# A change to a kernel

A Trainium2 kernel in Tile for eight cores. Each change is traced through the code before it is run; then its result is given, and at the end why.

## The inputs

From the reference program:

~~~python
D_MODEL = 1024
BATCH = 1
SEQ = 1024
DEPTH = 1
LRU_WIDTH = D_MODEL
LRU_HEADS = 8
LRU_HEAD_DIM = LRU_WIDTH // LRU_HEADS
LRU_C = 8.0
CONV_WIDTH = 4
DN_HEADS = 8
DN_HEAD_K = 128
DN_HEAD_V = 128
DN_KEY_DIM = DN_HEADS * DN_HEAD_K
DN_VALUE_DIM = DN_HEADS * DN_HEAD_V
DN_CONV_DIM = 2 * DN_KEY_DIM + DN_VALUE_DIM
CHUNK = 64
D_MIX = LRU_WIDTH + DN_VALUE_DIM
D_IN = 2 * LRU_WIDTH + DN_CONV_DIM + DN_VALUE_DIM + 2 * DN_HEADS
SPLITS = [LRU_WIDTH, 2 * LRU_WIDTH, 2 * LRU_WIDTH + DN_CONV_DIM,
          2 * LRU_WIDTH + DN_CONV_DIM + DN_VALUE_DIM,
          2 * LRU_WIDTH + DN_CONV_DIM + DN_VALUE_DIM + DN_HEADS]
EPS = 1e-6
kernel_name = "hymba_rglru_gated_deltanet_trunk"
_drawn_inputs = setup_float32
def setup_float32(seed: int = 0) -> dict:
    key = jax.random.key(0)
    ks = jax.random.split(key, 20)
    nrm = jax.random.normal
    L = DEPTH
    x = nrm(ks[0], (BATCH, SEQ, D_MODEL), jnp.float32)
    norm_w = 1.0 + 0.01 * nrm(ks[1], (L, D_MODEL), jnp.float32)
    w_in = nrm(ks[2], (L, D_MODEL, D_IN), jnp.float32) * D_MODEL ** -0.5
    lru_conv_w = nrm(ks[3], (L, CONV_WIDTH, LRU_WIDTH), jnp.float32) * CONV_WIDTH ** -0.5
    lru_conv_b = 0.01 * nrm(ks[4], (L, LRU_WIDTH), jnp.float32)
    lru_wa = nrm(ks[5], (L, LRU_HEADS, LRU_HEAD_DIM, LRU_HEAD_DIM), jnp.float32) * LRU_HEAD_DIM ** -0.5
    lru_ba = 0.01 * nrm(ks[6], (L, LRU_WIDTH), jnp.float32)
    lru_wx = nrm(ks[7], (L, LRU_HEADS, LRU_HEAD_DIM, LRU_HEAD_DIM), jnp.float32) * LRU_HEAD_DIM ** -0.5
    lru_bx = 0.01 * nrm(ks[8], (L, LRU_WIDTH), jnp.float32)
    a0 = jax.random.uniform(ks[9], (L, LRU_WIDTH), jnp.float32, 0.9, 0.999)
    s = a0 ** (1.0 / LRU_C)
    lru_lambda = jnp.log(s) - jnp.log1p(-s)
    lru_norm_w = 1.0 + 0.01 * nrm(ks[10], (L, LRU_WIDTH), jnp.float32)
    dn_conv_w = nrm(ks[11], (L, CONV_WIDTH, DN_CONV_DIM), jnp.float32) * CONV_WIDTH ** -0.5
    dn_A_log = jnp.log(jax.random.uniform(ks[12], (L, DN_HEADS), jnp.float32, 1.0, 16.0))
    dt = jnp.exp(jax.random.uniform(ks[13], (L, DN_HEADS), jnp.float32,
                                    float(np.log(1e-3)), float(np.log(1e-1))))
    dn_dt_bias = dt + jnp.log(-jnp.expm1(-dt))
    dn_norm_w = 1.0 + 0.01 * nrm(ks[14], (L, DN_HEAD_V), jnp.float32)
    w_out = nrm(ks[15], (L, D_MIX, D_MODEL), jnp.float32) * D_MIX ** -0.5
    final_norm_w = 1.0 + 0.01 * nrm(ks[16], (D_MODEL,), jnp.float32)
    return {"x": x, "norm_w": norm_w, "w_in": w_in, "lru_conv_w": lru_conv_w,
            "lru_conv_b": lru_conv_b, "lru_wa": lru_wa, "lru_ba": lru_ba, "lru_wx": lru_wx,
            "lru_bx": lru_bx, "lru_lambda": lru_lambda, "lru_norm_w": lru_norm_w,
            "dn_conv_w": dn_conv_w, "dn_A_log": dn_A_log, "dn_dt_bias": dn_dt_bias,
            "dn_norm_w": dn_norm_w, "w_out": w_out, "final_norm_w": final_norm_w}
def setup_float32(seed=0):
    import zlib
    import numpy as np
    out = dict(_drawn_inputs(seed))
    spreads = {}
    factors = {'norm_w': 18.871,
     'lru_ba': 64.0,
     'lru_bx': 61.613,
     'lru_norm_w': 200.0,
     'dn_norm_w': 200.0,
     'final_norm_w': 184.742,
     'lru_conv_b': 26.392}
    for name, (base, spread) in spreads.items():
        noise = np.random.default_rng([zlib.crc32(name.encode()), seed]).standard_normal(out[name].shape)
        drawn = base * np.exp(spread * noise) if base else spread * noise
        out[name] = __import__('jax').numpy.asarray(drawn.astype(out[name].dtype))
    for name, factor in factors.items():
        out[name] = (out[name] * factor).astype(out[name].dtype)
    return out
def setup_inputs():
    return {k: jnp.asarray(v).astype(jnp.bfloat16) for k, v in setup_float32(0).items()}
~~~

## The kernel

This version passes the check below.

~~~python
import math
import concourse.bass as bass
from concourse import mybir
BF = mybir.dt.bfloat16
F32 = mybir.dt.float32
A = mybir.AluOpType
AF = mybir.ActivationFunctionType
ET = mybir.EngineType
GRP = [list(range(8))]
CORES = ("core_a", "core_b", "hbm")
NOSYNC = mybir.DependencyInfo(mybir.DependencyClass.NoSync, mybir.DependencyReason.DATA)
SYNC = mybir.DependencyInfo(mybir.DependencyClass.Sync, mybir.DependencyReason.DATA)
def input_shard_spec():
    return {
        "lru_conv_w": (None, None, CORES),
        "lru_conv_b": (None, CORES),
        "lru_wa": (None, CORES, None, None),
        "lru_ba": (None, CORES),
        "lru_wx": (None, CORES, None, None),
        "lru_bx": (None, CORES),
        "lru_lambda": (None, CORES),
        "lru_norm_w": (None, CORES),
        "dn_A_log": (None, CORES),
        "dn_dt_bias": (None, CORES),
    }
def kernel(tc, ins, outs):
    nc = tc.nc
    V, S, T, G = nc.vector, nc.scalar, nc.tensor, nc.gpsimd
    pid = nc.partition_id()
    x = ins["x"][0]
    wv = ins["w_in"][0].rearrange("(k p) c -> p k c", p=128)
    wg = wv[:, :, 0:6144].rearrange("p k (g c) -> p k g c", g=6)
    out = outs[0][0]
    SETS = ["natural_log_exp_and_others", "exp_and_others", "silu_and_others", "natural_log_exp_and_others", "silu_and_others", "natural_log_exp_and_others"]
    phases = {i: [] for i in range(6)}
    def order(i, ph):
        for q in phases.get(ph, []):
            tc.add_manual_dep(i.ins, q.ins.name, NOSYNC, reason="table order")
    def table(ph):
        pre = S.preload_act_table_set(SETS[ph])
        order(pre, ph - 1)
        if ph:
            phases[ph - 1].append(pre)
    def act(ph, **kw):
        i = S.activation(**kw)
        if ph is not None:
            order(i, ph - 1)
            phases[ph].append(i)
        return i
    with (
        tc.sbuf_pool(name="sb", bufs=1) as sb,
        tc.psum_pool(name="pp", bufs=4) as pp,
        tc.psum_pool(name="pc", bufs=4) as pc_,
        nc.allow_non_contiguous_dma(reason="small parameter columns"),
        tc.manual_schedule(engines={ET.PE, ET.Activation, ET.DVE}),
    ):
        def ps(dt=F32, n=512):
            return pp.tile([128, n], dt, name="ps", tag="ps")
        def psc(dt=F32, n=512):
            return pc_.tile([128, n], dt, name="psc", tag="psc")
        def t_(shape, dt, name, tag=None):
            return sb.tile(shape, dt, name=name, tag=tag or name)
        def H(h, n=512):
            return slice(h * n, h * n + n)
        def c4(t):
            return t.rearrange("p (c t) -> p c t", t=128)
        table(0)
        xTp = [t_([128, 2, 1024], BF, "xT%d" % k, ("thr", "thi", "tu", "a2")[k]) for k in range(4)]
        xT = [xTp[k // 2][:, k % 2] for k in range(8)]
        for k in range(8):
            nc.sync.dma_start_transpose(out=xT[k], in_=x[:, k * 128:k * 128 + 128])
        wt = [t_([128, 8, 128], BF, "w%d" % g) for g in range(6)]
        def loadw(g, eng):
            return eng.dma_start(out=wt[g][:], in_=wg[:, :, g, bass.ds(pid * 128, 128)])
        nwc = t_([128, 8], BF, "nwc")
        wba = t_([128, 8, 16], BF, "wba")
        prw = t_([128, 128], BF, "prw")
        prm = t_([128, 2], BF, "prm")
        loadw(3, S)
        loadw(2, S)
        S.dma_start(out=wba[:], in_=wv[:, :, 6144:6160])
        G.dma_start(out=nwc[:], in_=ins["norm_w"][0].rearrange("(k p) -> p k", p=128))
        V.memset(prw[:], 0.0)
        ident = t_([128, 128], BF, "ident")
        G.memset(ident[:], 1.0)
        def sel(t, pattern, op, base, cm):
            G.affine_select(out=t, in_=t, pattern=pattern, compare_op=op, fill=0.0, base=base, channel_multiplier=cm)
        sel(ident[:], [[1, 128]], A.is_equal, 0, -1)
        ones = t_([128, 512], BF, "ones")
        V.memset(ones[:], 1.0)
        o1k = t_([128, 128], BF, "o1k")
        V.memset(o1k[:], 1.0 / 1024)
        cst = t_([128, 4], F32, "cst")
        V.memset(cst[:, 0:1], 1e-6)
        V.memset(cst[:, 1:2], 1.28e-10)
        V.memset(cst[:, 2:3], 1e-18)
        V.memset(cst[:, 3:4], math.log(0.5))
        ones32 = t_([128, 128], F32, "ones32")
        V.memset(ones32[:], 1.0)
        o128 = t_([128, 128], BF, "o128")
        V.memset(o128[:], 1.0 / 128)
        inv = t_([128, 64, 128], BF, "inv", "every")
        zt = [None] + [inv[:, 8 * (l - 1):8 * l] for l in range(1, 7)]
        X = inv[:, 48:56]
        XT = inv[:, 56:64]
        for l in range(1, 7):
            V.tensor_copy(out=zt[l], in_=ident[:].unsqueeze(1).to_broadcast([128, 8, 128]))
        for g in (1, 0, 2):
            G.dma_start(out=prw[10 + 4 * g:14 + 4 * g, :], in_=ins["dn_conv_w"][0][:, bass.ds(pid * 128 + g * 1024, 128)])
        for j, nm in enumerate(("dn_A_log", "dn_dt_bias")):
            G.dma_start(out=prm[:, j:j + 1], in_=ins[nm][0:1, 0:1].to_broadcast([128, 1]))
        G.dma_start(out=prw[0:4, :], in_=ins["lru_conv_w"][0])
        for r, nm in ((7, "lru_lambda"), (5, "lru_ba"), (6, "lru_bx"), (4, "lru_conv_b"), (8, "lru_norm_w"), (9, "dn_norm_w")):
            G.dma_start(out=prw[r:r + 1, :], in_=ins[nm][:, :])
        tri32 = t_([128, 128], F32, "tri32")
        G.memset(tri32[:], 1.0)
        sel(tri32[:], [[1, 128]], A.is_ge, 0, -1)
        mk2 = t_([128, 2, 128], BF, "mk2")
        G.memset(mk2[:], 1.0)
        sel(mk2[:, 0], [[1, 128]], A.is_gt, 0, -1)
        sel(mk2[:, 1], [[1, 128]], A.is_ge, 0, -1)
        lvm = t_([128, 7, 128], BF, "lvm")
        for l in range(7):
            b = 1 << l
            n = 64 // b
            m = lvm[:, l].rearrange("p (n o) -> p n o", o=2 * b)
            G.memset(lvm[:, l], 0.0)
            G.memset(m[:, :, b:2 * b], -1.0)
            sel(m, [[-2 * b, n], [0, 2 * b]], A.is_ge, 0, 1)
            sel(m, [[2 * b, n], [0, 2 * b]], A.is_ge, b - 1, -1)
        for g in (0, 4, 1, 5):
            loadw(g, nc.sync)
        xo = t_([128, 1024], BF, "xo")
        nc.sync.dma_start(out=xo[:], in_=x[bass.ds(pid * 128, 128), :])
        wa = t_([128, 2, 128], BF, "wa")
        nc.sync.dma_start(out=wa[:, 0], in_=ins["lru_wa"][0, 0])
        nc.sync.dma_start(out=wa[:, 1], in_=ins["lru_wx"][0, 0])
        wo = t_([128, 16, 1024], BF, "wo")
        wov = ins["w_out"][0].rearrange("(k p) d -> p k d", p=128)
        for i in range(4):
            nc.sync.dma_start(out=wo[:, 4 * i:4 * i + 4], in_=wov[:, 4 * i:4 * i + 4])
        fw = t_([128, 1024], BF, "fw")
        nc.sync.dma_start(out=fw[:], in_=ins["final_norm_w"][:].partition_broadcast(128))
        pending = []
        def later(fn):
            pending.append(fn)
        def flush(n=None):
            while pending:
                pending.pop(0)()
        queue = []
        def F(n):
            for _ in range(n):
                due, pending[:] = list(pending), []
                if queue:
                    try:
                        next(queue[0])
                    except StopIteration:
                        queue.pop(0)
                for fn in due:
                    fn()
        def drain(until):
            while until in queue:
                F(1)
        warm = psc()
        for i in range(14):
            T.matmul(warm[:], lhsT=o1k[:], rhs=ones[:], start=True, stop=True)
        nwf = t_([128, 8], F32, "nwf")
        V.tensor_copy(out=nwf[:], in_=nwc[:])
        hT = t_([128, 8, 1024], BF, "hT")
        sq = [t_([128, 1024], BF, "sq%d" % i) for i in range(3)]
        sa = sq[2]
        acck = [ps(), ps()]
        accq = [ps(), ps()]
        wb = t_([128, 8, 2], BF, "wb")
        vpid = V.partition_id()
        def mm(o, g, k, h):
            T.matmul(o[:], lhsT=wt[g][:, k], rhs=hT[:, k, H(h)], start=k == 0, stop=k == 7)
        for k in range(8):
            V.tensor_scalar(out=hT[:, k], in0=xT[k], scalar1=nwf[:, k:k + 1], scalar2=None, op0=A.mult)
            s = sq[k % 2] if k else sa
            for h in range(2) if k == 7 else (None,):
                c = H(h) if k == 7 else slice(0, 1024)
                act(None, out=s[:, c], in_=xT[k][:, c], func=AF.Square)
                if k:
                    V.tensor_tensor(out=sa[:, c], in0=sa[:, c], in1=s[:, c], op=A.add)
            for g, a_ in ((3, acck), (2, accq)):
                for h in range(2):
                    mm(a_[h], g, k, h)
            if k == 5:
                for j in range(2):
                    V.tensor_copy(out=wb[:, :, j:j + 1], in_=wba[:, :, bass.ds(vpid + 8 * j, 1)])
        rs = t_([128, 1024], F32, "rs")
        pss = [psc(), psc()]
        for h in range(2):
            T.matmul(pss[h][:], lhsT=o1k[:], rhs=sa[:, H(h)], start=True, stop=True)
        for h in range(2):
            act(0, out=rs[:, H(h)], in_=pss[h][:], func=AF.Ln, bias=cst[:, 0:1])
            act(0, out=rs[:, H(h)], in_=rs[:, H(h)], func=AF.Exp, scale=-0.5)
        pads = {}
        def evac(o, name, h, pad=3):
            if h == 0:
                pads[name] = t_([128, 1024 + pad], BF, "pad_" + name)
                if pad:
                    V.memset(pads[name][:, 0:pad], 0.0)
            V.tensor_tensor(out=pads[name][:, pad + h * 512:pad + h * 512 + 512], in0=o[:], in1=rs[:, H(h)], op=A.mult)
        def proj(g, name, pad=3):
            for h in range(2):
                o = ps()
                for k in range(8):
                    mm(o, g, k, h)
                    if k % 2:
                        if k == 7:
                            later(lambda o=o, h=h: evac(o, name, h, pad))
                        yield
        def conv1(name, d0, h, alloc):
            p = alloc()
            for j in range(4):
                T.matmul(p[:], lhsT=dg[:, d0 + j], rhs=pads[name][:, h * 512 + j:h * 512 + j + 512], start=j == 0, stop=j == 3)
            return p
        def conv(name, d0, fn):
            for h in range(2):
                p = ps()
                for j in range(4):
                    T.matmul(p[:], lhsT=dg[:, d0 + j], rhs=pads[name][:, h * 512 + j:h * 512 + j + 512], start=j == 0, stop=j == 3)
                    if j % 2:
                        if j == 3:
                            later(lambda p=p, h=h: fn(p, h))
                        yield
        ppr = psc(BF, 128)
        T.transpose(ppr[:], prw[:], ident[:])
        pf = t_([128, 24], F32, "pf")
        V.tensor_copy(out=pf[:, 0:22], in_=ppr[:, 0:22])
        V.tensor_copy(out=pf[:, 22:24], in_=prm[:])
        dg = t_([128, 16, 128], BF, "dg")
        for j in range(4):
            V.tensor_scalar(out=dg[:, j], in0=ident[:], scalar1=pf[:, 14 + j:15 + j], scalar2=0.5, op0=A.mult, op1=A.mult)
        for d, c in ((4, 10), (12, 0), (8, 18)):
            G.tensor_tensor(out=dg[:, d:d + 4], in0=ident[:].unsqueeze(1).to_broadcast([128, 4, 128]), in1=pf[:, c:c + 4].unsqueeze(2).to_broadcast([128, 4, 128]), op=A.mult)
        lam = t_([128, 4], F32, "lam")
        V.tensor_scalar(out=lam[:, 0:1], in0=pf[:, 7:8], scalar1=-1.0, scalar2=None, op0=A.mult)
        V.tensor_tensor(out=lam[:, 1:2], in0=lam[:, 0:1], in1=pf[:, 7:8], op=A.min)
        for h in range(2):
            evac(acck[h], "k", h)
        pb = psc()
        for c in range(8):
            for k in range(8):
                T.matmul(pb[:, 2 * c:2 * c + 2], lhsT=hT[:, k, c * 128:c * 128 + 128], rhs=wb[:, k], start=k == 0, stop=k == 7)
        for c in range(8):
            T.matmul(pb[:, 16 + c:17 + c], lhsT=rs[0:1, c * 128:c * 128 + 128], rhs=ones32[0:1, 0:1], start=True, stop=True)
        ck = [conv1("k", 0, h, psc) for h in range(2)]
        tk = t_([128, 20, 8], F32, "tk")
        beta, sp, ab, g_, gc, e1, e2, el, s1, nk, ssk, gl, half, rt, be, al = (tk[:, i] for i in range(16))
        V.memset(half, 0.5)
        V.tensor_copy(out=rt, in_=pb[:, 16:24])
        ba = pb[:, 0:16].rearrange("p (c t) -> p t c", t=2)
        V.tensor_tensor(out=al, in0=ba[:, 1], in1=rt, op=A.mult)
        nea = t_([128, 1], F32, "nea")
        act(0, out=nea[:], in_=pf[:, 22:23], func=AF.Exp)
        act(0, out=lam[:, 1:2], in_=lam[:, 1:2], func=AF.Exp)
        act(0, out=lam[:, 1:2], in_=lam[:, 1:2], func=AF.Ln, bias=1.0)
        V.tensor_scalar(out=sp, in0=al, scalar1=pf[:, 23:24], scalar2=None, op0=A.add)
        V.scalar_tensor_tensor(out=ab, in0=sp, scalar=-1.0, in1=sp, op0=A.mult, op1=A.min)
        act(0, out=ab, in_=ab, func=AF.Exp)
        act(0, out=ab, in_=ab, func=AF.Ln, bias=1.0)
        V.tensor_tensor(out=be, in0=ba[:, 0], in1=rt, op=A.mult)
        V.tensor_scalar(out=beta, in0=be, scalar1=-1.0, scalar2=80.0, op0=A.mult, op1=A.min)
        evac(accq[0], "q", 0)
        table(1)
        V.scalar_tensor_tensor(out=sp, in0=sp, scalar=0.0, in1=ab, op0=A.max, op1=A.add)
        V.tensor_scalar(out=g_, in0=sp, scalar1=nea[:], scalar2=-1.0, op0=A.mult, op1=A.mult)
        evac(accq[1], "q", 1)
        px_ = proj(0, "x")
        queue.append(px_)
        F(1)
        pgc = psc()
        T.matmul(pgc[:, 0:8], lhsT=tri32[:], rhs=g_, start=True, stop=True)
        T.matmul(pgc[:, 8:16], lhsT=ones32[:], rhs=g_, start=True, stop=True)
        pg = [None, None]
        dif = t_([128, 8, 128], F32, "dif", "f4a")
        dec = t_([128, 8, 128], BF, "dec")
        dm = t_([128, 8, 2, 128], BF, "dm")
        V.tensor_copy(out=gc, in_=pgc[:, 0:8])
        V.tensor_copy(out=gl, in_=pgc[:, 8:16])
        F(1)
        pg[0] = psc()
        for c in range(4):
            T.matmul(pg[0][:, c * 128:c * 128 + 128], lhsT=g_[:, c:c + 1].to_broadcast([128, 128]), rhs=tri32[:], start=True, stop=True)
        qkv = t_([128, 8, 3, 128], BF, "qkv")
        thk = t_([128, 1024], F32, "thk", "f4c")
        ksq = t_([128, 8, 128], BF, "ksq", "hsq")
        act(1, out=beta, in_=beta, func=AF.Exp)
        act(1, out=thk[:, H(0)], in_=ck[0][:], func=AF.Tanh)
        act(1, out=thk[:, H(1)], in_=ck[1][:], func=AF.Tanh)
        V.scalar_tensor_tensor(out=qkv[:, 0:4, 0], in0=c4(thk[:, H(0)]), scalar=1.0, in1=c4(ck[0][:]), op0=A.add, op1=A.mult)
        V.tensor_tensor(out=ksq[:, 0:4], in0=qkv[:, 0:4, 0], in1=qkv[:, 0:4, 0], op=A.mult)
        F(1)
        for c in range(4):
            V.tensor_scalar(out=dif[:, c], in0=pg[0][:, c * 128:c * 128 + 128], scalar1=gc[:, c:c + 1], scalar2=0.0, op0=A.subtract, op1=A.min)
        act(1, out=dec[:, 0:4], in_=dif[:, 0:4], func=AF.Exp)
        V.scalar_tensor_tensor(out=qkv[:, 4:8, 0], in0=c4(thk[:, H(1)]), scalar=1.0, in1=c4(ck[1][:]), op0=A.add, op1=A.mult)
        pg[1] = psc()
        for c in range(4):
            T.matmul(pg[1][:, c * 128:c * 128 + 128], lhsT=g_[:, 4 + c:5 + c].to_broadcast([128, 128]), rhs=tri32[:], start=True, stop=True)
        for c in range(4):
            act(None, out=dif[:, 4 + c], in_=pg[1][:, c * 128:c * 128 + 128], func=AF.Relu, scale=-1.0, bias=gc[:, 4 + c:5 + c])
        act(1, out=dec[:, 4:8], in_=dif[:, 4:8], func=AF.Exp, scale=-1.0)
        V.tensor_tensor(out=ksq[:, 4:8], in0=qkv[:, 4:8, 0], in1=qkv[:, 4:8, 0], op=A.mult)
        V.tensor_scalar(out=beta, in0=beta, scalar1=1.0, scalar2=None, op0=A.add)
        V.reciprocal(out=beta, in_=beta)
        V.tensor_tensor(out=dm[:, 0:4, 0], in0=dec[:, 0:4], in1=mk2[:, 0:1].to_broadcast([128, 4, 128]), op=A.mult)
        na = t_([128, 2, 8, 128], BF, "na")
        pk = [None, None]
        pkk = [None, None]
        for h in range(2):
            cs = slice(4 * h, 4 * h + 4)
            pk[h] = psc()
            for c in range(4 * h, 4 * h + 4):
                T.matmul(pk[h][:, c:c + 1], lhsT=ksq[:, c], rhs=ones[:, 0:1], start=True, stop=True)
            pkk[h] = psc()
            for c in range(4):
                T.matmul(pkk[h][:, c * 128:c * 128 + 128], lhsT=qkv[:, 4 * h + c, 0], rhs=qkv[:, 4 * h + c, 0], start=True, stop=True)
            V.tensor_scalar(out=ssk[:, cs], in0=pk[h][:, cs], scalar1=1e-6, scalar2=None, op0=A.add)
            V.reciprocal(out=s1[:, cs], in_=ssk[:, cs])
            V.tensor_tensor(out=s1[:, cs], in0=s1[:, cs], in1=beta[:, cs], op=A.mult)
            if h == 0:
                F(2)
        V.tensor_tensor(out=dm[:, 4:8, 0], in0=dec[:, 4:8], in1=mk2[:, 0:1].to_broadcast([128, 4, 128]), op=A.mult)
        G.tensor_tensor(out=nk, in0=ssk, in1=half, op=A.pow)
        for h in range(2):
            hh = slice(4 * h, 4 * h + 4)
            G.tensor_tensor(out=dm[:, hh, 1], in0=dec[:, hh], in1=mk2[:, 1:2].to_broadcast([128, 4, 128]), op=A.mult)
        def naev(v, h, p, eng):
            for c in range(4):
                cc_ = 4 * h + c
                if eng is V:
                    V.scalar_tensor_tensor(out=na[:, v, cc_], in0=p[:, c * 128:c * 128 + 128], scalar=s1[:, cc_:cc_ + 1], in1=dm[:, cc_, v], op0=A.mult, op1=A.mult)
                else:
                    act(None, out=na[:, v, cc_], in_=p[:, c * 128:c * 128 + 128], func=AF.Copy, scale=s1[:, cc_:cc_ + 1])
            if eng is S:
                hh = slice(4 * h, 4 * h + 4)
                V.tensor_tensor(out=na[:, v, hh], in0=na[:, v, hh], in1=dm[:, hh, v], op=A.mult)
        idb = ident[:].unsqueeze(1).to_broadcast([128, 4, 128])
        NL = [t_([128, 8, 128], BF, "NL%d" % l, "NL%d" % (l % 4)) for l in range(7)]
        def mask(l, h, eng):
            hh = slice(4 * h, 4 * h + 4)
            eng.tensor_tensor(out=NL[l][:, hh], in0=na[:, 0, hh], in1=lvm[:, l:l + 1].to_broadcast([128, 4, 128]), op=A.mult)
        def first(h):
            c0 = 4 * h
            pz = psc()
            for c in range(4):
                T.matmul(pz[:, c * 128:c * 128 + 128], lhsT=NL[0][:, c0 + c], rhs=ident[:], start=True, stop=False)
                T.matmul(pz[:, c * 128:c * 128 + 128], lhsT=ident[:], rhs=ident[:], start=False, stop=True)
            V.tensor_tensor(out=XT[:, c0:c0 + 4], in0=NL[0][:, c0:c0 + 4], in1=idb, op=A.add)
            S.copy(out=X[:, c0:c0 + 4], in_=c4(pz[:]))
        def geo(l):
            b = 1 << l
            n = 64 // b
            def part(t, c, odd, m=1):
                return t[:, c:c + m].rearrange("p c (n e o) -> p c n e o", e=2, o=b)[:, :, :, odd, :]
            def pv(t):
                return t[:, 0:256].rearrange("p (c n o) -> p c n o", c=4, o=b)
            return b, n, part, pv
        def zstep(l, h):
            b, n, part, pv = geo(l)
            c0 = 4 * h
            pz = psc()
            for c in range(4):
                T.matmul(pv(pz)[:, c], lhsT=NL[l][:, c0 + c], rhs=part(X, c0 + c, 0)[:, 0], start=True, stop=True)
            ide = ident[:].rearrange("p (n e o) -> p n e o", e=2, o=b)[:, :, 0, :].unsqueeze(1).to_broadcast([128, 4, n, b])
            V.tensor_tensor(out=part(zt[l], c0, 0, 4), in0=pv(pz), in1=ide, op=A.add)
        def pstep(l, h):
            b, n, part, pv = geo(l)
            c0 = 4 * h
            z = zt[l]
            if l < 6:
                px = psc()
                for c in range(4):
                    T.matmul(pv(px)[:, c], lhsT=XT[:, c0 + c], rhs=part(z, c0 + c, 0)[:, 0], start=True, stop=True)
                S.copy(out=part(X, c0, 0, 4), in_=pv(px))
            pxt = psc()
            for c in range(4):
                T.matmul(pv(pxt)[:, c], lhsT=z[:, c0 + c], rhs=part(XT, c0 + c, 1)[:, 0], start=True, stop=True)
            if h:
                V.tensor_copy(out=part(XT, c0, 1, 4), in_=pv(pxt))
            else:
                S.copy(out=part(XT, c0, 1, 4), in_=pv(pxt))
        kg = t_([128, 8, 2, 128], BF, "kg")
        ak = t_([128, 8, 128], BF, "ak")
        qg = t_([128, 8, 128], BF, "qg")
        egB = t_([128, 1024], BF, "egB")
        xc = t_([128, 1024], BF, "xc")
        thr = t_([128, 1024], F32, "thr")
        thi = t_([128, 1024], F32, "thi")
        tu = t_([128, 1024], F32, "tu")
        hb = t_([128, 2], F32, "hb")
        def bcol(t, h):
            return t[:, 4 * h:4 * h + 4].unsqueeze(2).to_broadcast([128, 4, 128])
        def silu_to(slot):
            def fn(p, h):
                act(2, out=qkv[:, 4 * h:4 * h + 4, slot], in_=c4(p[:]), func=AF.Silu)
            return fn
        def xcf(p, h):
            act(None, out=xc[:, H(h)], in_=p[:], func=AF.Identity, bias=pf[:, 4:5])
        def kq():
            for h in range(2):
                p = ps()
                for c in range(4):
                    T.matmul(p[:, c * 128:c * 128 + 128], lhsT=qkv[:, 4 * h + c, 0], rhs=qkv[:, 4 * h + c, 1], start=True, stop=True)
                later(lambda p=p, h=h: naev(1, h, p, S if h else V))
                yield
        def ktrans():
            for h in range(2):
                p = ps(BF, 512)
                for c in range(4):
                    T.transpose(p[:, c * 128:c * 128 + 128], qkv[:, 4 * h + c, 0], ident[:])
                def ev(p=p, h=h):
                    V.tensor_tensor(out=kg[:, 4 * h:4 * h + 4, 0], in0=c4(p[:]), in1=bcol(e1, h), op=A.mult)
                    V.tensor_tensor(out=ak[:, 4 * h:4 * h + 4], in0=c4(p[:]), in1=bcol(e2, h), op=A.mult)
                later(ev)
                yield
        def vtrans():
            for h in range(2):
                p = ps(BF, 512)
                for c in range(4):
                    T.transpose(p[:, c * 128:c * 128 + 128], qkv[:, 4 * h + c, 2], ident[:])
                later(lambda p=p, h=h: V.tensor_tensor(out=kg[:, 4 * h:4 * h + 4, 1], in0=c4(p[:]), in1=bcol(nk, h), op=A.mult))
                yield
        def lamcols():
            V.scalar_tensor_tensor(out=lam[:, 0:1], in0=lam[:, 0:1], scalar=0.0, in1=lam[:, 1:2], op0=A.max, op1=A.add)
            V.tensor_scalar(out=lam[:, 1:2], in0=lam[:, 0:1], scalar1=-4.0, scalar2=None, op0=A.mult)
            V.tensor_scalar(out=lam[:, 2:3], in0=lam[:, 0:1], scalar1=-8.0, scalar2=None, op0=A.mult)
            V.tensor_scalar(out=lam[:, 3:4], in0=lam[:, 0:1], scalar1=4.0, scalar2=None, op0=A.mult)
            V.tensor_scalar(out=hb[:], in0=pf[:, 5:7], scalar1=0.5, scalar2=None, op0=A.mult)
        def gates():
            for h in range(2):
                for w_, th in ((0, thr), (1, thi)):
                    p = ps()
                    T.matmul(p[:], lhsT=wa[:, w_], rhs=xc[:, H(h)], start=True, stop=True)
                    later(lambda p=p, w_=w_, th=th, h=h: act(2, out=th[:, H(h)], in_=p[:], func=AF.Tanh, scale=0.5, bias=hb[:, w_:w_ + 1]))
                    if w_ == 0:
                        later(lambda h=h: act(2, out=tu[:, H(h)], in_=thr[:, H(h)], func=AF.Tanh, scale=lam[:, 3:4], bias=lam[:, 3:4]))
                yield
        naev(0, 0, pkk[0], V)
        mask(0, 0, V)
        first(0)
        naev(0, 1, pkk[1], S)
        mask(1, 0, V)
        mask(2, 0, G)
        F(2)
        for h in range(2):
            act(1, out=egB[:, H(h)], in_=pg[h][:], func=AF.Exp)
        act(1, out=e1, in_=gc, func=AF.Exp)
        act(1, out=el, in_=gl, func=AF.Exp)
        V.tensor_tensor(out=e2, in0=gl, in1=gc, op=A.subtract)
        act(1, out=e2, in_=e2, func=AF.Exp)
        table(2)
        mask(0, 1, V)
        first(1)
        mask(1, 1, V)
        mask(2, 1, G)
        for l in range(3, 7):
            for h in range(2):
                mask(l, h, G)
        V.tensor_tensor(out=e2, in0=e2, in1=s1, op=A.mult)
        lamcols()
        queue += [conv("q", 4, silu_to(1)), proj(4, "v"), conv("x", 12, xcf), kq(), conv("v", 8, silu_to(2)), gates(), ktrans(), vtrans()]
        last = queue[-1]
        zlp, zdp = proj(1, "l", 0), proj(5, "d", 0)
        queue += [zlp, zdp]
        for l in range(1, 7):
            zstep(l, 0)
            if l > 1:
                pstep(l - 1, 1)
            F(1)
            pstep(l, 0)
            zstep(l, 1)
            F(2)
        pstep(6, 1)
        drain(last)
        G.tensor_tensor(out=qg[:], in0=qkv[:, :, 1], in1=c4(egB[:]), op=A.mult)
        F(1)
        av = t_([128, 1024], F32, "av", "f4c")
        a2 = t_([128, 1024], F32, "a2")
        hl = t_([128, 1024], F32, "hl")
        hsq = t_([128, 1024], BF, "hsq")
        rl = t_([128, 1024], F32, "rl", "f4a")
        yl = t_([128, 1024], BF, "yl")
        zs = {}
        def norm_mm(sqs, h):
            p = psc()
            for i, s_ in enumerate(sqs):
                T.matmul(p[:], lhsT=o128[:], rhs=s_[:, H(h)], start=i == 0, stop=i == len(sqs) - 1)
            return p
        def rln(ph, rs_, p, h, bias):
            act(ph, out=rs_[:, H(h)], in_=p[:], func=AF.Ln, bias=bias)
            act(ph, out=rs_[:, H(h)], in_=rs_[:, H(h)], func=AF.Exp, scale=-0.5)
        def lru():
            table(3)
            for h in range(2):
                act(3, out=a2[:, H(h)], in_=thr[:, H(h)], func=AF.Exp, scale=lam[:, 2:3], bias=lam[:, 2:3])
                V.scalar_tensor_tensor(out=thi[:, H(h)], in0=thi[:, H(h)], scalar=1.0, in1=xc[:, H(h)], op0=A.add, op1=A.mult)
                yield
                V.scalar_tensor_tensor(out=tu[:, H(h)], in0=a2[:, H(h)], scalar=1.0, in1=tu[:, H(h)], op0=A.add, op1=A.mult)
                act(3, out=av[:, H(h)], in_=thr[:, H(h)], func=AF.Exp, scale=lam[:, 1:2], bias=lam[:, 1:2])
                yield
            for h in range(2):
                act(3, out=tu[:, H(h)], in_=tu[:, H(h)], func=AF.Ln, bias=cst[:, 2:3])
                act(3, out=tu[:, H(h)], in_=tu[:, H(h)], func=AF.Exp, scale=0.5, bias=cst[:, 3:4])
                yield
            for h in range(2):
                V.tensor_tensor(out=thi[:, H(h)], in0=thi[:, H(h)], in1=tu[:, H(h)], op=A.mult)
                V.tensor_tensor_scan(out=hl[:, H(h)], data0=av[:, H(h)], data1=thi[:, H(h)], initial=0.0 if h == 0 else hl[:, 511:512], op0=A.mult, op1=A.add)
                yield
            for h in range(2):
                act(None, out=hsq[:, H(h)], in_=hl[:, H(h)], func=AF.Square)
                yield
            for h in range(2):
                rln(3, rl, norm_mm([hsq], h), h, cst[:, 0:1])
                yield
            for h in range(2):
                V.scalar_tensor_tensor(out=yl[:, H(h)], in0=hl[:, H(h)], scalar=pf[:, 8:9], in1=rl[:, H(h)], op0=A.mult, op1=A.mult)
                yield
            while True:
                yield
        lru_ = lru()
        def L(n):
            for _ in range(n):
                next(lru_)
        wu = t_([128, 8, 2, 128], BF, "wu")
        mt = t_([128, 8, 128], BF, "mt")
        q2 = t_([128, 8, 128], BF, "q2")
        def wuf(h):
            for c2 in range(2):
                p = psc()
                for u in range(2):
                    c = 4 * h + 2 * c2 + u
                    T.matmul(p[:, u * 256:u * 256 + 256], lhsT=XT[:, c], rhs=kg[:, c], start=True, stop=True)
                S.copy(out=wu[:, 4 * h + 2 * c2:4 * h + 2 * c2 + 2], in_=p[:].rearrange("p (c a t) -> p c a t", c=2, a=2))
        def mtf(h):
            pm = psc()
            pq = psc()
            for c in range(4):
                T.matmul(pm[:, c * 128:c * 128 + 128], lhsT=wu[:, 4 * h + c, 0], rhs=ak[:, 4 * h + c], start=True, stop=True)
            for c in range(4):
                V.scalar_tensor_tensor(out=mt[:, 4 * h + c], in0=ident[:], scalar=el[:, 4 * h + c:4 * h + c + 1], in1=pm[:, c * 128:c * 128 + 128], op0=A.mult, op1=A.subtract)
            for c in range(4):
                T.matmul(pq[:, c * 128:c * 128 + 128], lhsT=wu[:, 4 * h + c, 0], rhs=na[:, 1, 4 * h + c], start=True, stop=True)
            V.tensor_tensor(out=q2[:, 4 * h:4 * h + 4], in0=qg[:, 4 * h:4 * h + 4], in1=c4(pq[:]), op=A.subtract)
        wuf(0)
        F(1)
        wuf(1)
        L(1)
        mtf(0)
        F(2)
        L(1)
        mtf(1)
        F(1)
        L(1)
        st = t_([128, 8, 128], BF, "st")
        po = [None, None]
        def out_c(c):
            if c % 4 == 0:
                po[c // 4] = psc()
            o_ = po[c // 4][:, (c % 4) * 128:(c % 4) * 128 + 128]
            T.matmul(o_, lhsT=wu[:, c, 1], rhs=na[:, 1, c], start=True, stop=c == 0)
            if c:
                T.matmul(o_, lhsT=st[:, c], rhs=q2[:, c], start=False, stop=True)
        for c in range(8):
            if c < 7:
                p = psc()
                T.matmul(p[:, 0:128], lhsT=ak[:, c], rhs=wu[:, c, 1], start=True, stop=c == 0)
                if c:
                    T.matmul(p[:, 0:128], lhsT=mt[:, c], rhs=st[:, c], start=False, stop=True)
                S.copy(out=st[:, c + 1], in_=p[:, 0:128])
            if c:
                out_c(c - 1)
            F(2)
            L(1)
        out_c(7)
        drain(zdp)
        L(14)
        flush()
        table(4)
        qsq = t_([128, 8, 128], BF, "qsq")
        osq = t_([128, 1024], BF, "osq")
        zl = t_([128, 1024], BF, "zl")
        zd = t_([128, 1024], BF, "zd")
        for h in range(2):
            act(4, out=zl[:, H(h)], in_=pads["l"][:, H(h)], func=AF.Silu)
            V.tensor_tensor(out=yl[:, H(h)], in0=yl[:, H(h)], in1=zl[:, H(h)], op=A.mult)
        for h in range(2):
            act(4, out=zd[:, H(h)], in_=pads["d"][:, H(h)], func=AF.Silu)
        table(5)
        act(None, out=qsq[:], in_=qkv[:, :, 1], func=AF.Square, scale=0.128)
        for h in range(2):
            act(None, out=osq[:, H(h)], in_=po[h][:], func=AF.Square)
        ylr = t_([128, 8, 128], BF, "ylr", "sq1")
        ydr = t_([128, 8, 128], BF, "ydr", "sq2")
        def a2a(dst, src):
            with tc.collective(replica_groups=GRP, shared_outs=[dst[:]], sems=1) as cc:
                (rv,) = cc.sems
                inc = cc.remote_dma_broadcast_einops(dst[:], src[:].rearrange("p (s t) -> p s t", s=8), remote_sem=rv, rearrange="R p S t -> S p R t")
                cc.wait_inc(rv, inc, acquire=[dst[:]])
        a2a(ylr, yl)
        rd = t_([128, 1024], F32, "rd", "f4b")
        yd = t_([128, 1024], BF, "yd")
        qsf = qsq[:].rearrange("p c t -> p (c t)")
        for h in range(2):
            rln(5, rd, norm_mm([osq, qsf], h), h, cst[:, 1:2])
            V.scalar_tensor_tensor(out=yd[:, H(h)], in0=po[h][:], scalar=pf[:, 9:10], in1=rd[:, H(h)], op0=A.mult, op1=A.mult)
            V.tensor_tensor(out=yd[:, H(h)], in0=yd[:, H(h)], in1=zd[:, H(h)], op=A.mult)
        a2a(ydr, yd)
        hr = t_([128, 1024], F32, "hr", "f4a")
        fo = [ps(), ps()]
        for src, o in ((ylr, 0), (ydr, 8)):
            for h in range(2):
                for r in range(8):
                    T.matmul(fo[h][:], lhsT=src[:, r], rhs=wo[:, o + r, H(h)], start=o + r == 0, stop=o + r == 15)
        junk = t_([128, 1024], BF, "junk", "osq")
        fs = t_([128, 4], F32, "fs")
        for h in range(2):
            V.tensor_tensor(out=hr[:, H(h)], in0=fo[h][:], in1=xo[:, H(h)], op=A.add)
            act(None, out=junk[:, H(h)], in_=hr[:, H(h)], func=AF.Square, accum_out=fs[:, h:h + 1])
        V.tensor_tensor(out=fs[:, 2:3], in0=fs[:, 0:1], in1=fs[:, 1:2], op=A.add)
        act(5, out=fs[:, 3:4], in_=fs[:, 2:3], func=AF.Ln, scale=1.0 / 1024, bias=cst[:, 0:1])
        act(5, out=fs[:, 3:4], in_=fs[:, 3:4], func=AF.Exp, scale=-0.5)
        mine = t_([128, 1024], BF, "mine", "yl")
        V.scalar_tensor_tensor(out=mine[:], in0=hr[:], scalar=fs[:, 3:4], in1=fw[:], op0=A.mult, op1=A.mult)
        every = t_([128, 8, 1024], BF, "every_t", "every")
        with tc.collective(replica_groups=GRP, shared_outs=[every[:]], sems=1) as cc:
            (rv,) = cc.sems
            inc = cc.remote_dma_broadcast_einops(every[:], mine[:], remote_sem=rv, repeat="R p f -> S p R f")
            cc.wait_inc(rv, inc, acquire=[every[:]])
        nc.sync.dma_start(out=out.rearrange("(r p) f -> p r f", p=128), in_=every[:])
~~~

## The check

Each version is built for the chip and then run in the instruction-level simulator with its race detector on. The run must end, and the outputs must be finite and agree with the reference within bounds. A version can fail by a data race, a semaphore race, a deadlock, NaN or inf, wrong values, a read of memory that it has not written, or a refusal by the build. The simulator fills memory that was never written with NaN and refuses most reads of bytes that still belong to an earlier tile. Tile gives a tile its slot at its first write; tiles of one tag take their slots in the order in which the code first writes them, while other ready work may be reordered; a deadlock over slots is found when the kernel is built.

## Change 1, to the kernel above

~~~diff
--- before.py
+++ after.py
@@ -1,6 +1,7 @@
 import math
 import concourse.bass as bass
 from concourse import mybir
+from concourse.replica_groups import get_cc_xor_peer_info
 BF = mybir.dt.bfloat16
 F32 = mybir.dt.float32
 A = mybir.AluOpType
@@ -629,6 +630,11 @@
         every = t_([128, 8, 1024], BF, "every_t", "every")
         with tc.collective(replica_groups=GRP, shared_outs=[every[:]], sems=1) as cc:
             (rv,) = cc.sems
-            inc = cc.remote_dma_broadcast_einops(every[:], mine[:], remote_sem=rv, repeat="R p f -> S p R f")
-            cc.wait_inc(rv, inc, acquire=[every[:]])
+            total = sum(get_cc_xor_peer_info(r, r).peer_dma_mask.bit_count() for r in range(8))
+            for arm in tc.SwitchCoreId([ET.Pool], n=128):
+                r = arm.logical % 8
+                to = get_cc_xor_peer_info(arm.logical, r)
+                cc.remote_dma(every[:, r], mine[:], remote_sem=rv, pid=to.peer_pid, routing_id=to.peer_routing_id, dma_engine_mask=to.peer_dma_mask)
+                if r == 0:
+                    cc.wait_inc(rv, total, acquire=[every[:]])
         nc.sync.dma_start(out=out.rearrange("(r p) f -> p r f", p=128), in_=every[:])
~~~

### Trace

1. Hunk one imports `get_cc_xor_peer_info`. It touches no memory. Hunk two replaces the broadcast of `mine` into `every` and its unconditional wait. The replacement is a Pool switch on core id with 128 arms, one `cc.remote_dma` per arm into `every[:, r]`, and a wait on `rv` only in arms with `r == 0`. The tag "every" (previously `inv`), `rv` and the final `nc.sync.dma_start` are involved. No PSUM bank, shape or tag changes.

2. Operands: `every[:, r]` is [128, 1024] bf16 and `mine[:]` is [128, 1024] bf16, so shapes and dtypes agree. `r = arm.logical % 8` stays in 0..7, inside dim 1 of `every`. Slot `r` is 2 KiB per partition and eight of them fill 16 KiB, the size of `inv` (64*128*2 bytes). No space is added. The definitions of `cc.remote_dma` and `tc.SwitchCoreId` are not printed, so their legality cannot be settled from these lines.

3. Which peer is addressed? The helper's name says XOR, and its second argument is `r`, the core's own low three bits. Arm 0: r=0, peer 0^0=0, slot 0. Arm 1: r=1, peer 1^1=0, slot 1. Arm 5: peer 5^5=0, slot 5. Arm 7: peer 7^7=0, slot 7. Arm 13, outside the first group: r=5, peer 8. Each core therefore sends exactly once, to the first core of its group. There is no loop over the eight peers inside an arm. The removed call had `repeat="R p f -> S p R f"`, which filled all eight slots on every core.

4. Does the semaphore count agree? `total` sums the bit counts of `get_cc_xor_peer_info(r, r).peer_dma_mask` for r=0..7, which are the same eight (core, offset) pairs that send in arms 0..7. If each engine in the mask posts one increment, core 0 receives exactly `total`. The Trainium skill on DMA says completion increments count participating engines and that only the full count means the data landed. Core 0 waits for the whole sum, not a partial value, so no early pass is visible. The count rests on the unprinted helper, yet sender and waiter use the same masks.

5. Can a sender overwrite core 0's `inv` while it is still in use? `shared_outs=[every[:]]` is kept from the passing collective, and a collective carries ready signals that peers wait for. The eight writes land in disjoint slots, so they do not collide with each other. How ready signals are matched inside a switch arm is not printed. No cycle is visible, because cores 1 to 7 send without waiting on `rv`, and core 0 needs only their sends and its own.

6. Is `mine` ready and stable? It is produced by the `V.scalar_tensor_tensor` with `fs` and `fw`, read by the Pool arm's DMA, and never rewritten. That read closes on Tile's dependency tracking of `mine`.

7. What do cores 1 to 7 read at the end? The unconditional last line is `nc.sync.dma_start(out=out.rearrange(...), in_=every[:])`, executed on all cores. On core 0 it follows `cc.wait_inc(rv, total, acquire=[every[:]])` and finds eight landed slots. On core 3, its only arm sends `mine` to core 0. No peer addresses core 3, it does not write its own `every[:, 3]`, and its arm has no wait. No byte of `every` on core 3 is ever written.

8. What do those bytes hold? The slot under tag "every" belonged to `inv`, whose `zt`, `X` and `XT` were written in the triangular inverse. So all 16 KiB per partition still hold another tile's finite data, not NaN. A simulator that refuses reads of an earlier tile's bytes stops at this DMA. Without that refusal, those cores' outputs would be wrong finite values. Nothing writes these bytes concurrently on cores 1 to 7, so this is not a race.

9. Could only core 0's output count? The change is self-consistent as a gather to core 0, and which cores' `out` is compared is not printed. The memory check, however, concerns the read itself, and that read occurs on seven cores on every schedule.

10. Weighing: counts, slots and peers agree for core 0, while cores 1 to 7 certainly read an unwritten `every` over the old `inv`. That is met before any comparison of values. The forecast is a refused read of another tile's data, with wrong values second, and a pass possible if only core 0 is observed.

Verdict before the run: it reads memory that it has not written, or goes out of bounds (chance of passing: 27 in 100).

### Result

The version read memory that it had not written, or went out of bounds.

~~~text
concourse.bass_interp.WorkerFailure: Worker process crashed during simulation: 2 (exit code 1), 3 (exit code 1), 4 (exit code 1), 5 (exit code 1), 7 (exit code 1)
Worker 2 raised RuntimeError: Attempt to read data for sbuf tensor every_t_1196 (id: 97) accessed memory that's potentially conflicting with
- inv_156 (line 63, id: 26)
(The other workers' errors are in this exception's `raised`, and on stderr.)
~~~

## Why change 1 failed

Another version passed the same check. Against the failing version:

~~~diff
--- before.py
+++ after.py
@@ -28,6 +28,7 @@
     nc = tc.nc
     V, S, T, G = nc.vector, nc.scalar, nc.tensor, nc.gpsimd
     pid = nc.partition_id()
+    spid = nc.sync.partition_id()
     x = ins["x"][0]
     wv = ins["w_in"][0].rearrange("(k p) c -> p k c", p=128)
     wg = wv[:, :, 0:6144].rearrange("p k (g c) -> p k g c", g=6)
@@ -637,4 +638,5 @@
                 cc.remote_dma(every[:, r], mine[:], remote_sem=rv, pid=to.peer_pid, routing_id=to.peer_routing_id, dma_engine_mask=to.peer_dma_mask)
                 if r == 0:
                     cc.wait_inc(rv, total, acquire=[every[:]])
-        nc.sync.dma_start(out=out.rearrange("(r p) f -> p r f", p=128), in_=every[:])
+        with tc.If(spid == 0):
+            nc.sync.dma_start(out=out.rearrange("(r p) f -> p r f", p=128), in_=every[:])
~~~

The rule comes from the message and the check: most reads of bytes still belonging to an earlier tile are refused, this DMA's among them. `every` takes the "every" tag with bufs=1, so its slot is the one `inv` filled: 64*128*2 = 16384 bytes per partition.

The removed broadcast pushed with `repeat="R p f -> S p R f"` and wrote all eight slots on every core; that protected the final read in the passing kernel. After the change each core runs one arm with one `cc.remote_dma` into `every[:, r]`. With offset `r` equal to its own low bits, the XOR peer is core 0 (the helper is not printed; its name and the result support this). Cores 1 to 7 receive nothing.

The final `nc.sync.dma_start` still runs on all of them. The `if r == 0:` wait does not stop it: the arms without the count are padded up, so the read starts and meets `inv`, as Worker 2 reports.

Both repair hunks matter: `spid` on the sync engine, and `with tc.If(spid == 0):` around the store. They cure the bad read, leaving a gather to core 0 that alone writes `out`. A chip would not refuse the read; cores 1 to 7 would store stale `inv` data (not run). Whether that hurts depends on whether anyone uses those stores, which is not printed.

The trace in hindsight. The forecast was right, and by the real cause. Step 7 decided it, with step 8 naming `inv`. One clause is false: step 10's "a pass possible if only core 0 is observed". The refused read ends the run whatever is compared, as step 9 already held.

The other numbers recount correctly: 2 KiB slots, 16 KiB in all, eight sends. Steps 3, 4 and 7 rested on the unprinted helper. The passing version settles that the count and slots work for core 0 in the simulator, and that a store from core 0 alone satisfies the check. The message lists workers 2, 3, 4, 5 and 7; it does not say why 1, 6 and 8 are absent.

To carry over. When a broadcast to all cores becomes a gather to one, check every later unconditional read of the destination on the cores that no longer receive, and ask which earlier tile's bytes its slot holds there.
